# A change to a kernel

A Trainium2 kernel in Tile. Each change is traced through the code before it is run; then its result is given, and at the end why.

## The inputs

From the reference program:

~~~python
D_MODEL = 2048
BATCH = 1
SEQ = 256
DEPTH = 1
N_MEM = 256
NORM_EPS = 1e-6
SSD_WIDTH = D_MODEL // 2
SSD_HEAD_DIM = 64
SSD_HEADS = SSD_WIDTH // SSD_HEAD_DIM
SSD_GROUPS = 2
SSD_HEADS_PER_GROUP = SSD_HEADS // SSD_GROUPS
SSD_STATE = 128
SSD_CONV = 4
SSD_CHUNK = 128
SSD_CONV_DIM = SSD_WIDTH + 2 * SSD_GROUPS * SSD_STATE
SSD_IN = SSD_WIDTH + SSD_CONV_DIM + SSD_HEADS
RWKV_WIDTH = D_MODEL - SSD_WIDTH
RWKV_HEAD_DIM = 64
RWKV_HEADS = RWKV_WIDTH // RWKV_HEAD_DIM
RWKV_DECAY_RANK = 96
RWKV_AAA_RANK = 96
RWKV_GATE_RANK = 256
RWKV_IN = 3 * RWKV_WIDTH + RWKV_DECAY_RANK + RWKV_AAA_RANK + RWKV_GATE_RANK
RWKV_LN_EPS = 64e-5
MIX_WIDTH = SSD_WIDTH + RWKV_WIDTH
D_IN = SSD_IN + RWKV_IN
XATTN_HEADS = 4
XATTN_HEAD_DIM = D_MODEL // XATTN_HEADS
D_FF = 4 * D_MODEL
N_Q_HEADS = 16
N_KV_HEADS = 2
HEAD_DIM = 64
Q_PER_KV = N_Q_HEADS // N_KV_HEADS
WINDOW = 128
BLOCK = 128
ATTN_WIDTH = N_Q_HEADS * HEAD_DIM
KV_WIDTH = N_KV_HEADS * HEAD_DIM
SSM_GROUP = 16
def setup_inputs(seed=0):
    out = dict(first_inputs(seed))
    for name, value in second_inputs(seed + 1).items():
        if name != "x":
            out[name + "_2"] = value
    return out
def setup_inputs(seed=0):
    import zlib
    import numpy as np
    out = dict(_drawn_inputs(seed))
    spreads = {}
    factors = {'ssd_conv_b': 5.883,
     'ssd_norm_g': 4.377,
     'rwkv_w2': 6.392,
     'rwkv_a0': 3.647,
     'rwkv_k_k': 4.021,
     'rwkv_k_a': 2.707,
     'rwkv_ln_w': 7.649,
     'rwkv_ln_b': 8.0,
     'norm_x_g': 8.0,
     'norm_mem_g': 8.0,
     'norm_ffn_g': 2.973,
     'attn_norm_g_2': 6.805,
     'b_in_2': 4.392,
     'attn_sinks_2': 17.051,
     'ssm_a_re_2': 64.0,
     'ssm_a_im_2': 30.192,
     'ssm_log_dt_2': 37.48,
     'ssm_b_re_2': 41.376,
     'ssm_b_im_2': 46.216,
     'ssm_c_re_2': 42.456,
     'ssm_c_im_2': 42.584,
     'b_glu_2': 8.0,
     'ffn_norm_g_2': 3.642,
     'conv_b_2': 5.382,
     'final_norm_g_2': 7.755}
    for name, (base, spread) in spreads.items():
        noise = np.random.default_rng([zlib.crc32(name.encode()), seed]).standard_normal(out[name].shape)
        drawn = base * np.exp(spread * noise) if base else spread * noise
        out[name] = __import__('jax').numpy.asarray(drawn.astype(out[name].dtype))
    for name, factor in factors.items():
        out[name] = (out[name] * factor).astype(out[name].dtype)
    return out
~~~

## The kernel

This version passes the check below. Parts that the changes do not touch are left out, as marked.

~~~python
import math
from contextlib import ExitStack
import numpy as np
import concourse.bass as bass
import concourse.tile as tile
from concourse import mybir
from concourse._compat import with_exitstack
F32 = mybir.dt.float32
F32R = mybir.dt.float32r
I32 = mybir.dt.int32
AF = mybir.ActivationFunctionType
ALU = mybir.AluOpType
AX = mybir.AxisListType
P = 128
S = 256
D = 2048
EPS = 1e-6
K0 = math.exp(-0.5)
RAW, AHEAD = 3, 4
NG, NM, NX = 42, 35, 6
NT, T2, NTM, KB = 6, 6, 8, 3
NMM, NMB, NMC = 4, 5, 7
WIDE = {"w_in": 8, "w1": 16, "w2a": 4, "w2b": 4, "w2c": 2, "w_out2": 4, "w_up": 22, "w_da": 4, "w_db": 4}
LIVE, OL, LAT, XS = 4, 4, 0.28, 1.0
VM, VT, XM = 2, 1, 8
_rw = [(n, i) for i in range(8) for n in "krv"]
_sd = [("bc", i) for i in range(4)] + [("xs", i) for i in range(8)] + [("z", i) for i in range(8)]
IN_TILES = [("pw", 0), ("pa", 0), ("pg", 0), ("pg", 1)]
for _r, _s in zip(range(0, 24, 4), (None, 0, 4, 8, 12, 16)):
    IN_TILES += _rw[_r:_r + 4] + ([] if _s is None else _sd[_s:_s + 4])
def _blocks(widths, k):
    out, off = [], 0
    nk = k // P
    for w in widths:
        units, kc = [], 1024 // w
        for c in range(0, nk, kc):
            n = min(kc, nk - c)
            units.append((c, n, off))
            off += P * n * w
        out.append((w, units))
    return out, off
def _flat(w, widths):
    k = w.shape[0]
    nk = k // P
    parts, col = [], 0
    for width in widths:
        blk, kc = w[:, col:col + width].reshape(nk, P, width), 1024 // width
        for c in range(0, nk, kc):
            parts.append(np.ascontiguousarray(blk[c:c + kc].transpose(1, 0, 2)).reshape(-1))
        col += width
    return np.concatenate(parts)
CUT_D = [512] * 3 + [256, 128, 128]
CUT_IN = [512] + [256] * 20 + [512]
CUT_K = [256] * 8
CUT_O = [256] * 8
SEQ = [("w_in", range(len(CUT_IN))), ("wk", range(len(CUT_K))), ("wv", range(4)), ("w_outa", range(len(CUT_O))), ("w_outb", range(len(CUT_O))), ("wq", range(4)), ("wo", range(4)),
       ("w1", range(6)), ("w2a", range(4)), ("w1", range(6, 11)), ("w2b", range(4)),
       ("w1", range(11, 16)), ("w2c", range(4)), ("w_in2", range(12)), ("w_ba", range(4)),
       ("w_glu", range(2)), ("w_bs", range(4)), ("w_out2", range(4)), ("w_up", range(11)), ("w_da", range(4)),
       ("w_up", range(11, 22)), ("w_db", range(len(CUT_D)))]
WIDTHS = {
    "w_in": CUT_IN,
    "wk": CUT_K, "wv": [512] * 4, "w_outa": CUT_O, "w_outb": CUT_O, "wq": [512] * 4, "wo": [512] * 4,
    "w1": [512] * 16, "w2a": [512] * 4, "w2b": [512] * 4, "w2c": [512] * 4,
    "w_in2": [512] * 11 + [256],
    "w_glu": [512] * 2, "w_ba": [512] * 4, "w_bs": [512] * 4, "w_out2": [512] * 4,
    "w_up": [512] * 22, "w_da": [512] * 4, "w_db": CUT_D,
}
KDIM = {
    "w_in": D, "wk": D, "wv": D, "w_outa": 1024, "w_outb": 1024, "wq": D, "wo": D, "w1": D, "w2a": 3072, "w2b": 2560, "w2c": 2560,
    "w_in2": D, "w_glu": 512, "w_ba": 1024, "w_bs": 512, "w_out2": D, "w_up": D, "w_da": 2816, "w_db": 2816,
}
VECS = [
    ("norm_mix_g", 16), ("norm_mem_g", 16), ("norm_x_g", 16), ("norm_ffn_g", 16), ("final_norm_g", 16),
    ("attn_norm_g_2", 16), ("ffn_norm_g_2", 16), ("final_norm_g_2", 16),
    ("mu_pw", 1), ("mu_pa", 1), ("mu_pg", 2), ("mu_r", 8), ("mu_k", 8), ("mu_v", 8),
    ("w0", 8), ("a0", 8), ("k_k", 8), ("k_a", 8), ("r_k", 8), ("ln_w", 8), ("ln_b", 8),
    ("conv_w", 48), ("conv_b", 12), ("ssd_d", 8), ("ssd_norm_g", 8),
    ("b_q", 8), ("b_k", 1), ("b_v", 1), ("b_u", 4), ("b_ga", 16), ("b_gs", 16),
    ("a_re", 16), ("a_im", 16), ("log_dt", 16), ("ssm_d", 4), ("b_glu", 8),
    ("conv2_w", 132), ("conv2_b", 44),
    ("dt_bias", 16), ("a_log", 16), ("sinks", 16),
]
VOFF, _o = {}, 0
for _n, _c in VECS:
    VOFF[_n] = _o
    _o += _c
NVEC = _o
def _cols(v):
    v = np.asarray(v).reshape(-1)
    n = -(-v.size // P) * P
    if n != v.size:
        v = np.concatenate([v, np.zeros(n - v.size, v.dtype)])
    return v.reshape(-1, P).T
def _consts():
    i = np.arange(P)
    cc = {}
    cc["ident"] = np.eye(P)
    le = (i[:, None] <= i[None, :]).astype(np.float32)
    lt = (i[:, None] < i[None, :]).astype(np.float32)
    cc["mk"] = np.concatenate([le, lt], 1)
    bo = np.kron(np.eye(2), np.ones((64, 64)))
    cc["bones"] = bo
    cc["bone2"] = np.kron(np.eye(2), np.ones((64, 1)))
    s = np.arange(2 * P)
    dist = i[:, None] + P - s[None, :]
    cc["dist"] = np.where((dist >= 0) & (dist < P), dist, 1e33)
    slopes = (2.0 ** (-8.0 * np.arange(1, 17, dtype=np.float32) / 16)).astype(np.float32)
    cc["nslope"] = np.tile(-slopes[None, :], (P, 1))
    return {k: np.ascontiguousarray(v, dtype=np.float32) for k, v in cc.items()}
CONSTS = _consts()
COFF, _o = {}, 0
for _n, _v in CONSTS.items():
    COFF[_n] = _o
    _o += _v.shape[1]
NCONST = _o
def host(inputs):
    a = {k: np.asarray(v) for k, v in inputs.items()}
    sq = {k: (v[0] if v.ndim > 1 and v.shape[0] == 1 else v) for k, v in a.items()}
    out = {}
    def tok(x):
        return np.ascontiguousarray(x.T.reshape(16, P, S).transpose(1, 0, 2)).reshape(P, 16 * S)
    out["x"] = tok(sq["x"])
    out["mem"] = tok(sq["mem"])
    w = sq["w_in"]
    z = lambda n: np.zeros((D, n), w.dtype)
    rb = 2576
    tile_of = lambda o, i: w[:, o + i * P:o + (i + 1) * P]
    src = {"pg": rb + 3264, "r": rb, "k": rb + 1024, "v": rb + 2048, "bc": 2048, "xs": 1024, "z": 0}
    cols = [np.concatenate([w[:, rb + 3072:rb + 3168], w[:, 2560:2576], z(16)], 1),
            np.concatenate([w[:, rb + 3168:rb + 3264], z(32)], 1)]
    cols += [tile_of(src[n], i) for n, i in IN_TILES[2:]]
    out["w_in"] = _flat(np.concatenate(cols, 1), WIDTHS["w_in"])
    for n, src in (("wk", "xattn_wk"), ("wv", "xattn_wv"), ("wq", "xattn_wq"), ("wo", "xattn_wo"), ("w1", "ffn_w1"),
                   ("w_out2", "w_out_2"), ("w_bs", "w_branch_ssm_2")):
        out[n] = _flat(sq[src], WIDTHS[n])
    out["w_outa"] = _flat(sq["w_out"][:1024], WIDTHS["w_outa"])
    out["w_outb"] = _flat(sq["w_out"][1024:], WIDTHS["w_outb"])
    out["w2a"] = _flat(sq["ffn_w2"][:3072], WIDTHS["w2a"])
    out["w2b"] = _flat(sq["ffn_w2"][3072:5632], WIDTHS["w2b"])
    out["w2c"] = _flat(sq["ffn_w2"][5632:], WIDTHS["w2c"])
    hperm = np.concatenate([np.concatenate([np.arange(h * 64, h * 64 + 64), np.arange((h + 8) * 64, (h + 8) * 64 + 64)])
                            for h in range(8)])
    w = sq["w_in_2"]
    b = sq["b_in_2"]
    out["w_in2"] = _flat(np.concatenate([w[:, 1024:1792], w[:, hperm], w[:, 1792:]], 1), WIDTHS["w_in2"])
    g = sq["w_glu_2"]
    bg = sq["b_glu_2"]
    gl, bgl = [], []
    for i in range(4):
        for o in (0, 512):
            gl.append(g[:, o + i * P:o + (i + 1) * P])
            bgl.append(bg[o + i * P:o + (i + 1) * P])
    out["w_glu"] = _flat(np.concatenate(gl, 1), WIDTHS["w_glu"])
    out["w_ba"] = _flat(sq["w_branch_attn_2"][hperm], WIDTHS["w_ba"])
    w = sq["w_up_2"]
    cols = []
    for i in range(22):
        cols += [w[:, 5632 + 256 * i:5632 + 256 * (i + 1)], w[:, 256 * i:256 * (i + 1)]]
    out["w_up"] = _flat(np.concatenate(cols, 1), WIDTHS["w_up"])
    out["w_da"] = _flat(sq["w_down_2"][:2816], WIDTHS["w_da"])
    out["w_db"] = _flat(sq["w_down_2"][2816:], WIDTHS["w_db"])
    mu = sq["rwkv_mu"]
    rep = lambda v: np.tile(np.asarray(v).reshape(1, -1), (P, 1))
    cw = sq["ssd_conv_w"].reshape(4, 1536)
    cb = sq["ssd_conv_b"]
    xperm = np.concatenate([np.arange(1024, 1536), np.arange(0, 1024)])
    vec = {n: _cols(sq[n]) for n in ("norm_mix_g", "norm_mem_g", "norm_x_g", "norm_ffn_g", "final_norm_g", "attn_norm_g_2",
                                     "ffn_norm_g_2", "final_norm_g_2", "ssd_norm_g")}
    vec.update(
        mu_pw=_cols(mu[3072:3168]), mu_pa=_cols(mu[3168:3264]), mu_pg=_cols(mu[3264:3520]),
        mu_r=_cols(mu[:1024]), mu_k=_cols(mu[1024:2048]), mu_v=_cols(mu[2048:3072]),
        conv_w=np.concatenate([_cols(cw[j][xperm]) for j in range(4)], 1), conv_b=_cols(cb[xperm]),
        ssd_d=_cols(np.repeat(sq["ssd_d"], 64)),
        b_q=_cols(b[:1024][hperm]), b_k=_cols(b[1024:1152]), b_v=_cols(b[1152:1280]), b_u=_cols(b[1280:1792]),
        b_ga=_cols(b[1792:3840]), b_gs=_cols(b[3840:5888]),
        a_re=_cols(sq["ssm_a_re_2"]), a_im=_cols(sq["ssm_a_im_2"]), log_dt=_cols(np.repeat(sq["ssm_log_dt_2"], 64)),
        ssm_d=_cols(sq["ssm_d_2"]), b_glu=_cols(np.concatenate(bgl)),
        conv2_w=np.concatenate([_cols(sq["conv_w_2"][j]) for j in range(3)], 1), conv2_b=_cols(sq["conv_b_2"]),
        dt_bias=rep(sq["ssd_dt_bias"]), a_log=rep(sq["ssd_a_log"]), sinks=rep(sq["attn_sinks_2"]),
    )
    for n in ("w0", "a0", "k_k", "k_a", "r_k", "ln_w", "ln_b"):
        vec[n] = _cols(sq["rwkv_" + n])
    out["vec"] = np.ascontiguousarray(np.concatenate([vec[n] for n, _ in VECS], 1))
    out["cst"] = np.concatenate(list(CONSTS.values()), 1)
    lora = np.stack([np.pad(sq["rwkv_w2"], ((0, 32), (0, 0))), np.pad(sq["rwkv_a2"], ((0, 32), (0, 0))),
                     sq["rwkv_g2"][:P], sq["rwkv_g2"][P:]], 1)
    out["lora"] = np.ascontiguousarray(lora.reshape(P, 4, 8, P).transpose(2, 0, 1, 3)).reshape(8, P, 4 * P)
    out["eye32"] = np.ascontiguousarray(np.tile(np.eye(32, dtype=np.float32).reshape(1, -1), (P, 1)))
    bl = np.zeros((2, P, 4, P), np.float32)
    cl = np.zeros((2, P, 16, 32), np.float32)
    for r, (bn, cn) in enumerate((("ssm_b_re_2", "ssm_c_re_2"), ("ssm_b_im_2", "ssm_c_im_2"))):
        bb, cc = sq[bn], sq[cn]
        for gg in range(32):
            i, e = gg // 2, gg % 2
            bl[r, 32 * (i % 4) + 16 * e:32 * (i % 4) + 16 * e + 16, i // 4, 64 * e:64 * e + 64] = bb[gg].T
            cl[r, 64 * e:64 * e + 64, i, 16 * e:16 * e + 16] = cc[gg].T
    out["s5b"] = np.ascontiguousarray(bl.transpose(1, 0, 2, 3)).reshape(P, -1)
    out["s5c"] = np.ascontiguousarray(cl.transpose(1, 0, 2, 3)).reshape(P, -1)
    return out
class Meter:
    FIXED = {"pe": 0.03, "dve": 0.07, "act": 0.09, "pool": 0.1}
    RATE = {"pe": 0.00167, "dve": 0.00105, "act": 0.00085, "pool": 0.0018}
    def __init__(self):
        self.clk = dict.fromkeys(self.FIXED, 0.0)
        self.t = 0.0
    def now(self):
        return self.clk["pe"]
    def charge(self, kind, n, dtype=F32):
        cost = self.FIXED[kind] + self.RATE[kind] * n if dtype == F32 else 0.000419 * n
        start = max(self.clk[kind], self.now())
        self.clk[kind] = start + cost
        self.t = max(self.t, start) + cost + LAT
class Metered:
    def __init__(self, meter, kind, eng):
        self.meter, self.kind, self.eng = meter, kind, eng
    def __getattr__(self, name):
        f = getattr(self.eng, name)
        if name == "dma_start":
            return f
        def call(o, *a, **k):
            self.meter.charge(self.kind, math.prod(o.shape[1:]), a[0].dtype if name == "matmul" else F32)
            return f(o, *a, **k)
        return call
class Engines:
    def __init__(self, nc, meter):
        self.sync = nc.sync
        self.vector, self.scalar = Metered(meter, "dve", nc.vector), Metered(meter, "act", nc.scalar)
        self.gpsimd, self.tensor = Metered(meter, "pool", nc.gpsimd), Metered(meter, "pe", nc.tensor)
class Late:
    def __init__(self, items, start):
        self.items, self.start = items, start
    def __getitem__(self, k):
        return self.items[self.start + k]
class Rows(dict):
    def __init__(self, net):
        super().__init__()
        self.net = net
    def __missing__(self, name):
        while name not in self:
            assert self.net.sides
            self.net.step(True)
        return self[name]
class Net:
    def __init__(self, ctx, tc, io):
        self.meter = Meter()
        self.tc, self.nc, self.io, self.ctx = tc, Engines(tc.nc, self.meter), io, ctx
        pool = lambda name, bufs, **k: ctx.enter_context(tc.tile_pool(name=name, bufs=bufs, **k))
        self.cp = pool("const", 1)
        self.rawp = pool("raw", RAW)
        self.whp = pool("wh", AHEAD)
        self.wlp = pool("wl", AHEAD)
        self.gp = pool("g", NG)
        self.ap = pool("act", 16)
        self.mctx = ctx.enter_context(ExitStack())
        self.mp = self.mctx.enter_context(tc.tile_pool(name="m", bufs=NM, side="right"))
        self.tp = pool("tmp", NT)
        self.sp = pool("small", 8)
        self.banks(NMM, "a")
        self.ready, self.raws, self.nraw, self.nunit = [], {}, 0, 0
        self.units, self.dmas = [], []
        for name, blocks in SEQ:
            allb = _blocks(WIDTHS[name], KDIM[name])[0]
            for b in blocks:
                width, us = allb[b]
                for c0, n, off in us:
                    self.units.append((name, b, width, c0, n, off))
        self.sides, self.nside, self.busy = [], 0, {}
        self.ncell = 0
        self.R, self.C, self.outs = Rows(self), Rows(self), 0
    def banks(self, n, phase):
        if phase != "a":
            self.bankctx.close()
        self.bankctx = self.ctx.enter_context(ExitStack())
        pool = lambda name, bufs: self.bankctx.enter_context(self.tc.tile_pool(name=name + phase, bufs=bufs, space=bass.MemoryType.PSUM))
        if n < 7:
            self.ps, self.ps2, self.mmp = pool("ps", 6 - n), pool("pd", 1), pool("mm", n)
        else:
            self.ps, self.mmp = pool("ps", 8 - n), pool("mm", n)
    def g(self, name, dt=F32, shape=(P, S)):
        return self.gp.tile(list(shape), dt, tag="g", name=name)
    def m(self, name):
        return self.mp.tile([P, S], F32, tag="g", name=name)
    def tm(self, name):
        return self.tp.tile([P, S], F32, tag="tm", name=name, bufs=NTM)
    def t(self, name, dt=F32, shape=(P, S)):
        return self.tp.tile(list(shape), dt, tag="t", name=name)
    def t2(self, name):
        return self.t2p.tile([P, 512], F32, tag="t2", name=name)
    def pair(self, pl, name, dt=F32):
        return pl.tile([P, 2, S], dt, tag="p", name=name)
    def small(self, name, n, kind="s"):
        return self.sp.tile([P, n], F32, tag=f"{kind}{n}", name=name)
    def pst(self, name):
        return self.ps.tile([P, 512], F32, tag="ps", name=name)
    def pst2(self, name):
        t = self.ps2.tile([P, 2, 512], F32, tag="pd", name=name)
        return [t[:, 0], t[:, 1]]
    def tt(self, o, a, b, op, e=None):
        return (e or self.nc.vector).tensor_tensor(o, a, b, op=op)
    def mul(self, o, a, b, e=None):
        return self.tt(o, a, b, ALU.mult, e)
    def add(self, o, a, b, e=None):
        return self.tt(o, a, b, ALU.add, e)
    def sub(self, o, a, b, e=None):
        return self.tt(o, a, b, ALU.subtract, e)
    def stt(self, o, a, s, b, op0, op1):
        return self.nc.vector.scalar_tensor_tensor(o, a, s, b, op0=op0, op1=op1)
    def ts(self, o, a, s1, s2, op0, op1=ALU.bypass, e=None):
        return (e or self.nc.vector).tensor_scalar(o, a, s1, s2, op0=op0, op1=op1)
    def act(self, o, a, f, **k):
        return self.nc.scalar.activation(o, a, f, **k)
    def split(self, src, name, scale=None, pools=None):
        if pools is None or isinstance(pools, tuple):
            hi, lo = ((pl or self.gp).tile([P, S], F32R, tag="g", name=name + e) for e, pl in zip("hl", pools or (None, None)))
            out = hi, lo
        else:
            out = self.pair(pools, name, F32R)
            hi, lo = out[:, 0], out[:, 1]
        if scale is None:
            self.act(hi, src, AF.Copy)
            self.sub(lo, src, hi.bitcast(F32))
        else:
            self.act(hi, src, AF.Copy, scale=scale)
            self.stt(lo, src, scale, hi.bitcast(F32), ALU.mult, ALU.subtract)
        return out
    def beside(self, mms):
        for n, (o, a, b, first, last) in enumerate(mms):
            ins = self.nc.tensor.matmul(o, a, b, start=first, stop=last)
            if n:
                self.tc.keep_in_program_order(ins)
    def side(self, gen, hop=0.0):
        self.sides.append([self.meter.t, gen, hop])
    def step(self, force=False):
        mt, keep = self.meter, self.meter.t
        if force and self.sides:
            mt.clk["pe"] = min([e[0] for e in self.sides if e[0] > mt.now()], default=mt.now())
        for e in list(self.sides):
            if e[0] <= mt.now():
                mt.t = max(e[0], mt.now())
                try:
                    next(e[1])
                    e[0] = mt.t + e[2]
                except StopIteration:
                    self.sides.remove(e)
        mt.t = keep
    def limited(self, kind, n, gen):
        while self.busy.get(kind, 0) >= n:
            yield
        self.busy[kind] = self.busy.get(kind, 0) + 1
        yield from gen
        self.busy[kind] -= 1
    def drain(self):
        while self.sides:
            self.step(True)
    def fetch(self, upto, between=None):
        while self.nraw < min(upto, len(self.units)):
            dn, db, dw, dc, dm, off = self.units[self.nraw]
            raw = self.rawp.tile([P, 1024], F32, tag="raw", name=f"raw_{dn}_{db}_{dc}")
            src = self.io[dn][off:off + P * dm * dw].rearrange("(p f) -> p f", p=P)
            for a, b in self.pieces(self.nraw, dm, dw):
                self.nc.sync.dma_start(raw[:, a:b], src[:, a:b])
                if between:
                    between.pop()()
            self.raws[self.nraw] = raw
            self.nraw += 1
    def pieces(self, unit, m, width):
        return [(k * width, (k + 1) * width) for k in range(m)] if unit == 0 else [(0, m * width)]
    def prep(self, between=None):
# ... lines 370 to 374 left out
        raw = self.raws.pop(self.nunit)[:, :m * width]
        wh = self.whp.tile([P, 1024], F32R, tag="wh", name=f"wh_{name}_{b}_{c0}")[:, :m * width]
        wl = self.wlp.tile([P, 1024], F32R, tag="wl", name=f"wl_{name}_{b}_{c0}")[:, :m * width]
# ... lines 378 to 385 left out
    def gemm(self, name, acts, evac, blocks=None, moving_w=False, hook=None):
        nc, mt = self.nc, self.meter
        widths = WIDTHS[name]
        nk = KDIM[name] // P
        cnt = 0
        for blk in (range(len(widths)) if blocks is None else blocks):
            width = widths[blk]
            wide = blk < WIDE.get(name, 0)
            base = sum(widths[:blk]) // P
            nt = 2 if moving_w else width // P
            pss = [self.mmp.tile([P, 512], F32, tag="mm", name=f"mm_{name}_{blk}_{i}") for i in range(nt)]
            for c in range(0, nk, 1024 // width):
# ... lines 398 to 435 left out
                if hook:
                    hook(cnt)
                self.prep()
                cnt += 1
    def rsqrt_small(self, v, n, name, kind="s", e=None):
        nc = self.nc
# ... lines 442 to 455 left out
    def col_sums(self, acc, name, pt=None):
        pt = self.pst(name) if pt is None else pt
        accs = acc if isinstance(acc, list) else [acc]
        for c in range(2):
            for k, a in enumerate(accs):
                self.nc.tensor.matmul(pt[:, c:c + 1], a[:, c * P:(c + 1) * P], self.ones, start=k == 0, stop=k == len(accs) - 1)
        return pt
    def bcast(self, col, name, pt=None):
        pt = self.pst(name) if pt is None else pt
        for c in range(2):
            self.nc.tensor.matmul(pt[:, c * P:(c + 1) * P], col[:, c:c + 1].broadcast_to((P, P)), self.ident,
                                  start=True, stop=True)
        return pt[:, :S]
    def rms_col(self, acc, n, eps, name, pt=None, e=None):
        kind = "s" if pt is None else "n"
        pt = self.col_sums(acc, name + "ss") if pt is None else self.col_sums(acc, name, pt)
        v = self.small(name + "v", 2, kind)
        self.ts(v, pt[:, 0:2], 1.0 / n, eps, ALU.mult, ALU.add)
        return self.rsqrt_small(v, 2, name, kind, e)
    def norm_rows(self, acc, n, eps, name, wait=1):
        for _ in range(wait):
            yield
        pt = self.pst(name + "ss") if name == "in" else self.mmp.tile([P, 512], F32, tag="mm", name=name + "ss")
        self.C[name] = self.rms_col(acc, n, eps, name, pt, self.nc.gpsimd if name == "in" else None)
        if wait:
            yield
        self.R[name] = self.row(self.C[name], "row_" + name, pt[:, S:])
        yield
    def row(self, col, name, pt=None):
        r = self.rowp.tile([P, S], F32, tag="row", name=name)
        self.act(r, self.bcast(col, name + "b", pt), AF.Copy)
        return r
    def v(self, name, i=0, n=1):
        o = VOFF[name] + i
        return self.vec[:, o:o + n]
    def c(self, name, a=0, b=None):
        o = COFF[name]
        return self.cst[:, o + a:o + (CONSTS[name].shape[1] if b is None else b)]
    def shift_mix(self, ut, mu, i, out, rows=P):
        self.act(out, ut[:rows, 4:260], AF.Copy, scale=self.half["1-" + mu][:rows, i:i + 1])
        self.stt(out, ut[:rows, 3:259], self.v(mu, i)[:rows], out, ALU.mult, ALU.add)
    def utile(self, ps, rB, name):
        ut = self.up.tile([P, 260], F32, tag="u", name=name)
        self.nc.gpsimd.memset(ut[:, 0:4], 0.0)
        self.mul(ut[:, 4:260], ps, rB)
        return ut
    def rwkv_prep(self, i, ur, uk, uv, qd):
# ... lines 503 to 512 left out
        nc.sync.dma_start(lo, self.io["lora"][i][:, 0:S])
        lws = self.split(lo, f"lora{i}")
        yield
        pt = self.pst(f"wa{i}")
# ... lines 517 to 521 left out
        cs = self.csp.tile([P, 2, 129], F32, tag="cs", name=f"cs{i}")
        e1 = self.csp.tile([P, 2, 129], F32, tag="cs", name=f"e1{i}")
# ... lines 524 to 530 left out
        sc = self.scp.tile([P, 1], F32, tag="sc", name=f"sc{i}")
# ... lines 532 to 540 left out
        ka, be, al, rh = (self.g(f"{n}{i}") for n in ("ka", "be", "al", "rh"))
# ... lines 542 to 552 left out
        nn = self.nnp.tile([P, 4], F32, tag="nn", name=f"nn{i}")
# ... lines 554 to 581 left out
    def rwkv_inv(self, qn, qd):
        nc = self.nc
        gp = nc.gpsimd
        iv = lambda n: self.ivp.tile([P, 1024], F32, tag="iv", name=f"{n}{qn}")
# ... lines 586 to 597 left out
        L = iv("L")
        nc.vector.transpose(L, Dt)
        W = iv("W")
        T = self.ivp.tile([P, 256], F32, tag="ivt", name=f"T{qn}", bufs=1)
# ... lines 602 to 613 left out
        Q, M = iv("Q"), iv("M")
# ... lines 615 to 654 left out
    def rwkv_out(self, i, qd):
        nc = self.nc
        st = qd[i]
        ka, be, al, rh, vt, nn, inv = (st["ka"], st["be"], st["al"], st["rh"], st["vt"], st["nn"], qd["inv"])
# ... lines 659 to 664 left out
        kbt = self.gp.tile([P, S], F32, tag="kb", name=f"kbt{i}", bufs=KB)
# ... lines 666 to 714 left out
        nc.sync.dma_start(lo, self.io["lora"][i][:, S:])
        lws = self.split(lo, f"lorg{i}")
        bs = self.small(f"bs{i}", 24)
        mv = self.small(f"mv{i}", 8)
# ... lines 719 to 742 left out
    def ssd_conv(self, j, ps, rB):
        ut = self.utile(ps, rB, f"uc{j}")
        w = lambda tap: self.half["conv_w"][:, tap * 12 + j:tap * 12 + j + 1]
        y = self.tm(f"cv{j}")
        self.act(y, ut[:, 4:260], AF.Identity, scale=w(3), bias=self.half["conv_b"][:, j:j + 1])
        for tap in (2, 1, 0):
            self.stt(y, ut[:, 1 + tap:257 + tap], w(tap), y, ALU.mult, ALU.add)
        o = self.m(f"xbc{j}")
        self.silu2(o, y)
        return o
    def silu2(self, o, y):
        self.act(o, y, AF.Tanh)
        self.stt(o, o, 1.0, y, ALU.add, ALU.mult)
    def ssd(self, u0):
        nc = self.nc
        s1 = self.ssdp
        sm = lambda n, k=32: s1.tile([P, k], F32, tag=n, name="ssd_" + n)
# ... lines 760 to 793 left out
        csh, csl, one = (s1.tile([P, k], F32R, tag=n, name="ssd_" + n) for n, k in (("csh", S), ("csl", S), ("one", 16)))
# ... lines 795 to 807 left out
        cb = s1.tile([P, 4, P], F32, tag="cb", name="cbm")
# ... lines 809 to 887 left out
    def sq_acc(self, acc, src, first, scale=None, e=None):
        kw = {} if scale is None else {"scale": scale}
        sq = acc if first else self.tm("sq")
        self.act(sq, src, AF.Square, **kw)
        if not first:
            self.add(acc, acc, sq, e)
    def hilo(self, o, a, b, first=True, last=True):
        (ah, al), (bh, bl) = a, b
        for q, (x, y) in enumerate(((ah, bh), (ah, bl), (al, bh))):
            self.nc.tensor.matmul(o, x, y, start=first and q == 0, stop=last and q == 2)
    def halves(self, hi, lo, src):
        self.act(hi, src, AF.Copy)
        self.sub(lo, src, hi.bitcast(F32))
        return hi, lo
    def xattn(self, h):
        nc = self.nc
        scale = 512 ** -0.5
        ks = [self.split(self.kT[4 * h + j], f"ks{h}{j}", pools=self.ap) for j in range(4)]
        yield
        pt = self.pst(f"sc{h}")
# ... lines 908 to 925 left out
        ph, pl = self.halves(*(self.t2p.tile([P, 2, S], F32R, tag="t2", name=f"pT{h}{e}") for e in "hl"),
                             pt.rearrange("p (a m) -> p a m", a=2))
        vs = [[self.halves(*(self.tp.tile([P, S], F32R, tag="tm", name=f"vs{h}{mt}{a}{e}", bufs=NTM) for e in "hl"), self.vtok[h][mt][a])
               for a in range(2)] for mt in range(2)]
        yield
        for j in range(0, 4, 2):
# ... lines 932 to 936 left out
            for jj in range(2):
                self.oT[4 * h + j + jj] = self.split(pt[:, jj * S:(jj + 1) * S], f"o{h}{j + jj}", pools=self.ap)
            yield
    def swa(self, i):
# ... lines 941 to 988 left out
        self.beside([(pt[h64(h), P:S], self.v2[:, h64(h)], t1[:, h], True, False) for h in range(2)]
                    + [(pt[h64(h), P:S], self.v2[:, P + 64 * h:P + 64 * h + 64], t1[:, 2 + h], False, True) for h in range(2)]
                    + [(pt[h64(h), :P], self.v2[:, h64(h)], t0[:, h * P:(h + 1) * P], True, True) for h in range(2)])
        self.at2[i] = self.split(pt[:, :S], f"at{i}")
        yield
    def cell(self, name, dt=F32):
        if self.ncell % 16 == 0:
            self.cells = self.g(f"cells{self.ncell // 16}")
        o = 16 * (self.ncell % 16)
        self.ncell += 1
        c = self.cells[:, o:o + 16]
        return c if dt == F32 else c.bitcast(dt)
    def exp_exact(self, x):
        T = self.cell
# ... lines 1003 to 1022 left out
    def s5_setup(self):
        nc = self.nc
        T = self.cell
        are, aim, ldt = self.v("a_re", 0, 16), self.v("a_im", 0, 16), self.v("log_dt", 0, 16)
# ... lines 1027 to 1086 left out
        self.s5mag = self.s5p.tile([P, 16], F32, tag="mag", name="mag")
# ... lines 1088 to 1091 left out
        self.czr = self.s5p.tile([P, 16, 32], F32, tag="czr", name="czr")
        self.czi = self.s5p.tile([P, 16, 32], F32, tag="czi", name="czi")
# ... lines 1094 to 1107 left out
        for b in range(2):
            c = self.s5p.tile([P, 16, 16], F32, tag=f"ct{b}", name=f"ct{b}")
            s = self.s5p.tile([P, 16, 16], F32, tag=f"st{b}", name=f"st{b}")
# ... lines 1111 to 1138 left out
        tmp = lambda n: self.tm(f"{n}{i}")
# ... lines 1140 to 1148 left out
    def s5(self):
# ... lines 1150 to 1153 left out
        for qd in range(4):
            uh, ul = self.split(self.u2[qd], f"u2s{qd}")
            bh, bl = self.s5b
            y = self.t(f"s5y{qd}")
# ... lines 1158 to 1166 left out
                    w = pair(pts[d])
                    ct, sn = (a.unsqueeze(1) for a in nxt)
                    nxt = self.s5_table(i0 + d + 1) if i0 + d < 15 else None
                    t1, t2 = pair(self.t2(f"r1_{i0 + d}")), pair(self.t2(f"r2_{i0 + d}"))
                    self.mul(t1, w, b2(ct))
                    self.mul(t2, w, b2(sn))
                    tabs.append((ct, sn))
                    turned.append((t1, t2))
                yield
                for d in range(2):
                    i = i0 + d
                    (ct, sn), (t1, t2) = tabs[d], turned[d]
                    self.add(t1[:, 0], t1[:, 0], t2[:, 1])
                    self.sub(t1[:, 1], t1[:, 1], t2[:, 0])
                    xi = pair(self.t2(f"xi_{i}"))
                    mg = self.s5mag[:, i:i + 1].broadcast_to((P, S))
                    for a in range(2):
                        nc.vector.tensor_tensor_scan(xi[:, a], mg, t1[:, a], 0.0, op0=ALU.mult, op1=ALU.add)
                    self.mul(t1, xi, b2(ct))
                    self.mul(t2, xi, b2(sn))
                    self.sub(t1[:, 0], t1[:, 0], t2[:, 1])
                    self.add(t1[:, 1], t1[:, 1], t2[:, 0])
                    rot.append(t1)
                    yield
                py = self.pst(f"py{qd}{e0}")
                self.beside([(py[32 * e:32 * e + 32, :S], cz[:, 4 * qd + e], rot[e - e0][:, a], a == 1, a == 0)
                             for a, cz in ((1, self.czi), (0, self.czr)) for e in (e0 + 1, e0)])
                r = slice(32 * e0, 32 * e0 + 64)
                self.stt(y[r], self.u2[qd][r], self.v("ssm_d", qd)[r], py[r, :S], ALU.mult, ALU.add)
                yield
            self.act(y, y, AF.Gelu)
            self.gl[qd] = self.split(y, f"gl{qd}")
            yield
@with_exitstack
def tile_net(ctx, tc, io, out):
    m = Net(ctx, tc, io)
    nc = m.nc
    pool = lambda name, bufs: ctx.enter_context(tc.tile_pool(name=name, bufs=bufs))
    m.rowp = pool("row", 2)
    m.t2p = pool("t2", T2)
    m.vec = m.cp.tile([P, NVEC], F32, tag="vec", name="vec")
    m.cst = m.cp.tile([P, NCONST], F32, tag="cst", name="cst")
    m.ident = m.c("ident")
    m.ones = m.cp.tile([P, 1], F32, tag="ones", name="ones")
    m.onesf = m.cp.tile([P, P], F32, tag="onesf", name="onesf")
    nc.gpsimd.memset(m.ones, 1.0)
    nc.gpsimd.memset(m.onesf, 1.0)
    R, C = m.R, m.C
    mixctx = ExitStack()
    mpool = lambda name, bufs: mixctx.enter_context(tc.tile_pool(name=name, bufs=bufs))
    m.csp = mpool("cs", 4)
    m.ivp = mpool("iv", 3)
    m.ssdp = mpool("ssd", 1)
    m.scp = mpool("sc", 6)
    m.nnp = mpool("nn", 8)
    m.up = mpool("u", 5)
    class Source:
        def __init__(self, src, gain, name, early):
            self.src, self.gain, self.name, self.early = src, gain, name, early
            self.acts, self.acc, self.raw = [None] * 16, m.m("acc" + name), {}
        def load(self, k):
            if k < 16:
                self.raw[k] = xt = (m.m if self.early else m.tm)(f"{self.name}{k}")
                nc.sync.dma_start(xt, io[self.src][:, k * S:(k + 1) * S])
        def split(self, k):
            if k < 16:
                xt = self.raw.pop(k)
                self.acts[k] = m.split(xt, f"{self.name}s{k}", scale=self.gain[:, k:k + 1], pools=m.ap)
                m.sq_acc(self.acc, xt, k == 0, e=nc.gpsimd)
                if k == 15:
                    m.side(m.norm_rows(self.acc, D, EPS, self.name, 0))
    gmix = m.cp.tile([P, 16], F32, tag="gmix", name="gmix")
    xs = Source("x", gmix, "in", True)
    ms = None
    more = (k for k in range(2, 16))
    loads = lambda n: [xs.load(k) for _, k in zip(range(n), more)]
    warm = m.cp.tile([P, 1], F32, tag="warm", name="warm")
    m.act(warm, m.ones, AF.Copy)
    first = lambda: (xs.load(0), nc.sync.dma_start(gmix, io["vec"][:, VOFF["norm_mix_g"]:VOFF["norm_mix_g"] + 16]))
    m.fetch(1, [lambda: xs.load(1), first])
    loads(2)
    m.fetch(2)
    loads(2)
    m.fetch(3)
    loads(2)
    xs.split(0)
    m.prep([lambda: None, lambda: xs.split(1)])
    loads(2)
    xs.split(2)
    xs.split(3)
    m.prep()
    loads(2)
    xs.split(4)
    xs.split(5)
    m.prep()
    m.half = {}
    def halves():
        for n, w in (("w0", 8), ("a0", 8), ("k_a", 8), ("conv_w", 48), ("conv_b", 12)):
            m.half[n] = t = m.cp.tile([P, w], F32, tag="half_" + n, name="half_" + n)
            m.ts(t, m.v(n, 0, w), 0.5, None, ALU.mult, e=nc.gpsimd)
        for n, w in (("mu_pw", 1), ("mu_pa", 1), ("mu_pg", 2), ("mu_r", 8), ("mu_k", 8), ("mu_v", 8)):
            m.half["1-" + n] = t = m.cp.tile([P, w], F32, tag="1-" + n, name="om_" + n)
            m.ts(t, m.v(n, 0, w), -1.0, 1.0, ALU.mult, ALU.add, e=nc.gpsimd)
    def hook_in(cnt):
        nonlocal ms
        if cnt == 2:
            nc.sync.dma_start(m.cst, io["cst"])
            m.bones = m.cp.tile([P, P], F32R, tag="bones", name="bonesr")
            m.act(m.bones, m.c("bones"), AF.Copy)
        if cnt == 3:
            nc.sync.dma_start(m.vec, io["vec"])
            halves()
        if cnt < 8:
            for k in (2 * cnt + 6, 2 * cnt + 7):
                xs.split(k)
            loads(2)
        j = cnt - 88
        if j == -2:
            ms = Source("mem", m.v("norm_mem_g", 0, 16), "mem", False)
        if j >= -2:
            for k in (2 * j + 4, 2 * j + 5):
                ms.load(k)
        if j >= 0:
            for k in (2 * j, 2 * j + 1):
                ms.split(k)
    m.mix = [None] * 16
    m.xbc, m.zs, m.pg = [], [], [None, None]
    us, quarters = {}, {}
    def quarter(q, qd):
        while len([1 for i in (2 * q, 2 * q + 1) if "bon" in qd.get(i, {})]) < 2:
            yield
        while m.outs < 2 * (q - 1):
            yield
        yield from m.limited("inv", 1, m.rwkv_inv(q, qd))
        for i in (2 * q, 2 * q + 1):
            m.side(m.limited("out", OL, m.rwkv_out(i, qd)))
    def evac_in(n, ps):
        rB = R["in"]
        kind, i = IN_TILES[n]
        if kind == "pw":
            u0 = m.utile(ps, rB, "u0")
            d = m.tm("pwm")
            m.shift_mix(u0, "mu_pw", 0, d[:96], rows=96)
            m.act(d[:96], d[:96], AF.Tanh)
            m.th = m.halves(*(m.mp.tile([P, S], F32R, tag="g", name="th" + e)[:96] for e in "hl"), d[:96])
            m.side(m.ssd(u0), XS)
        elif kind == "pa":
            u = m.utile(ps, rB, "upa")
            d = m.tm("pam")
            m.shift_mix(u, "mu_pa", 0, d[:96], rows=96)
            m.pa = m.halves(*(m.mp.tile([P, S], F32R, tag="g", name="pa" + e)[:96] for e in "hl"), d[:96])
        elif kind == "pg":
            u = m.utile(ps, rB, f"upg{n}")
            d = m.tm("pgm")
            m.shift_mix(u, "mu_pg", i, d)
            m.act(d, d, AF.Tanh, scale=0.5)
            m.ts(d, d, 0.5, 0.5, ALU.mult, ALU.add)
            m.pg[i] = m.split(d, f"pg{i}", pools=(m.mp, m.mp))
        elif kind in "krv":
            us[kind, i] = m.utile(ps, rB, f"u{kind}{i}")
            if kind == "v":
                qd = quarters.setdefault(i // 2, {})
                prep = m.rwkv_prep(i, us.pop(("r", i)), us.pop(("k", i)), us.pop(("v", i)), qd)
                next(prep)
                m.side(prep)
                if i % 2:
                    m.side(quarter(i // 2, qd))
        elif kind == "z":
            z, zh = m.m(f"z{i}"), m.tm(f"zh{i}")
            m.stt(zh, ps, 0.5, rB, ALU.mult, ALU.mult)
            m.silu2(z, zh)
            m.zs.append(z)
        else:
            m.xbc.append(m.ssd_conv(i if kind == "bc" else 4 + i, ps, rB))
    m.gemm("w_in", xs.acts, evac_in, hook=hook_in)
    xs = None
    m.kT = [None] * 16
    def evac_k(n, ps):
        m.kT[n] = m.m(f"kT{n}")
        m.mul(m.kT[n], ps, R["mem"])
    m.gemm("wk", ms.acts, evac_k)
    m.vtok = [[None, None] for _ in range(4)]
    def evac_v(blk, mt, ps):
        tl = []
        for a in range(2):
            o = (m.m if blk < VM else m.tm if blk == VT else m.g)(f"v{blk}{mt}{a}")
            m.ts(o, ps[:, a * S:(a + 1) * S], C["mem"][:, mt:mt + 1], None, ALU.mult)
            tl.append(o)
        m.vtok[blk][mt] = tl
    mix, xin, freed = [None] * 16, [None] * 16, 0
    def hook_wv(cnt):
        nonlocal freed
        if cnt >= 24:
            freed = cnt - 23
    def mix_split():
        for k in range(16):
            while m.mix[k] is None or freed < 1 + k // 2:
                yield
            mix[k] = m.split(m.mix[k], f"mix{k}", pools=m.ap)
            if k % 2:
                yield
    m.side(mix_split())
    m.gemm("wv", ms.acts, evac_v, moving_w=True, hook=hook_wv)
    ms = None
    late = tc.keep_in_program_order
    def hook_oa(cnt):
        for n in range(2 * cnt, min(2 * cnt + 2, 16)):
            xin[n] = (m.m if n < XM else m.g)(f"xin{n}")
            ins = nc.sync.dma_start(xin[n], io["x"][:, n * S:(n + 1) * S])
            late(ins)
    def evac_oa(n, ps):
        m.add(xin[n], xin[n], ps)
    m.gemm("w_outa", mix, evac_oa, hook=hook_oa)
    x = None
    def open_x():
        nonlocal x
        m.drain()
        mixctx.close()
        x = pool("x", 1).tile([P, 16, S], F32, tag="x", name="xres")
    def after(n, gvec, accs, name, nxt):
        nxt[n] = m.split(x[:, n], f"{name}{n}", scale=gvec, pools={"xu": m.ap, "xa": (None, m.mp if n < 8 else None)}.get(name, m.mp))
        for acc, sc in accs:
            m.sq_acc(acc, x[:, n], n == 0, sc)
    xa, acc1 = [None] * 16, m.g("acc1")
    def evac_o1(n, ps):
        if n == 0:
            open_x()
        m.add(x[:, n], xin[n], ps)
        xin[n] = None
        after(n, m.v("norm_x_g", n), [(acc1, None)], "xa", xa)
    m.gemm("w_outb", Late(mix, 8), evac_o1)
    mix = m.mix = None
    m.banks(NMB, "b")
    m.side(m.norm_rows(acc1, D, EPS, "x"))
    m.qT, m.oT = [None] * 16, [None] * 16
    def evac_q(n, ps):
        t = m.t(f"qT{n}")
        m.mul(t, ps, R["x"])
        m.qT[n] = m.split(t, f"qs{n}")
        if n % 4 == 3:
            m.side(m.xattn(n // 4))
# ... lines 1408 to 1410 left out
    def evac_wo(n, ps):
        if n == 0:
            m.qT = m.kT = m.vtok = None
            m.mctx.close()
            m.mp = ctx.enter_context(tc.tile_pool(name="mb", bufs=16, side="right"))
        m.add(x[:, n], x[:, n], ps)
        after(n, m.v("norm_ffn_g", n), [(acc2, None)], "xf", xf)
    m.gemm("wo", m.oT, evac_wo)
    m.oT = None
    def ffn_norm():
        yield from m.norm_rows(acc2, D, EPS, "ffn")
        rr = m.rowp.tile([P, S], F32, tag="row", name="row2sq")
        m.mul(rr, R["ffn"], R["ffn"])
        R["ffn2"] = rr
        yield
        yield from m.s5_setup()
    s5ctx = ExitStack()
    m.s5p = s5ctx.enter_context(tc.tile_pool(name="s5p", bufs=1))
    m.s5b = [m.s5p.tile([P, 2, 4, P], F32R, tag=f"s5b{e}", name=f"s5b{e}") for e in "hl"]
    for a in range(2):
        raw = m.t2(f"s5braw{a}")
# ... lines 1432 to 1436 left out
    fa = m.sp.tile([P, 16], F32, tag="fa", name="fa", bufs=1)
    late(m.mul(fa, m.v("final_norm_g", 0, 16), m.v("attn_norm_g_2", 0, 16)))
    xb, acc3, acc4 = [None] * 16, m.g("acc3"), m.g("acc4")
    for b0, b1, w2 in ((0, 6, "w2a"), (6, 11, "w2b"), (11, 16, "w2c")):
        hid = [None] * (4 * (b1 - b0))
        end = b1 == 16
        def evac_1(n, ps):
            z, t = m.t(f"z{n}"), m.t(f"zz{n}")
            m.act(z, ps, AF.Relu)
            m.stt(t, ps, 0.0, z, ALU.max, ALU.mult)
            hid[n - 4 * b0] = m.split(t, f"hid{n}", pools=m.ap if n - 4 * b0 < 16 else None)
        def evac_2(n, ps):
            t = m.t(f"f{n}")
            m.mul(t, ps, R["ffn2"])
            m.add(x[:, n], x[:, n], t)
            if end:
                after(n, fa[:, n:n + 1], [(acc3, None), (acc4, m.v("final_norm_g", n))], "xb", xb)
        m.gemm("w1", xf, evac_1, blocks=range(b0, b1))
        if end:
            xf = None
# ... lines 1457 to 1474 left out
    bq8 = m.sp.tile([P, 8], F32, tag="bq8", name="bq8", bufs=1)
    late(m.ts(bq8, m.v("b_q", 0, 8), 0.125, None, ALU.mult))
    bgh = m.sp.tile([P, 32], F32, tag="bgh", name="bgh", bufs=1)
    late(m.ts(bgh, m.v("b_ga", 0, 32), 0.5, None, ALU.mult))
    bglh = m.sp.tile([P, 8], F32, tag="bglh", name="bglh", bufs=1)
# ... lines 1480 to 1500 left out
            def vtr():
                yield
                pt = m.pst("v2")
                for c in range(2):
                    nc.tensor.transpose(pt[:, c * P:(c + 1) * P], vb[:, c * P:(c + 1) * P], m.ident)
                m.v2 = m.g("v2t")
                m.act(m.v2, pt[:, :S], AF.Copy)
# ... lines 1508 to 1521 left out
    def evac_glu(n, ps):
        if n % 2 == 0:
            pend[0] = t = m.t(f"gv{n}")
            m.ts(t, ps, m.v("b_glu", n), None, ALU.add)
        else:
            t = m.t(f"gg{n}")
            m.act(t, ps, AF.Tanh, scale=0.5, bias=bglh[:, n:n + 1])
            m.stt(t, t, 1.0, pend[0], ALU.add, ALU.mult)
            ss[n // 2] = m.split(t, f"ss{n}", scale=0.5)
    def evac_ba(n, ps):
        m.stt(sg[n], sg[n], 1.0, ps, ALU.add, ALU.mult)
    mg = [None] * 16
    def evac_bs(n, ps):
        m.stt(sg[16 + n], sg[16 + n], 1.0, ps, ALU.add, ALU.mult)
        m.add(sg[n], sg[n], sg[16 + n])
        mg[n] = m.split(sg[n], f"mg{n}", scale=0.5, pools=m.mp)
    m.gemm("w_ba", m.at2, evac_ba)
    m.gemm("w_glu", m.gl, evac_glu)
# ... lines 1540 to 1542 left out
    m.hx = pool("hx", NX)
    m.banks(NMC, "c")
    m.gemm("w_bs", ss, evac_bs)
    sg = ss = None
    xu, acc5 = [None] * 16, m.g("acc5")
    def evac_o2(n, ps):
        m.stt(x[:, n], x[:, n], m.v("final_norm_g", n), R["r3"], ALU.mult, ALU.mult)
        m.add(x[:, n], x[:, n], ps)
        after(n, m.v("ffn_norm_g_2", n), [(acc5, None)], "xu", xu)
    m.gemm("w_out2", mg, evac_o2)
    mg = None
    m.side(m.norm_rows(acc5, D, EPS, "up"))
# ... lines 1555 to 1557 left out
    for half in range(2):
        hid = [None] * 22
        def evac_up(n, ps):
# ... lines 1561 to 1570 left out
            else:
# ... lines 1572 to 1574 left out
                m.mul(t, t, y)
                hid[j % 22] = m.split(t, f"hd{n}", pools=m.mp if j % 22 < 16 else m.hx)
        def evac_d(n, ps):
            m.add(x[:, n], x[:, n], ps)
            if half:
                if n < 15:
                    m.sq_acc(acc6, x[:, n], n == 0)
                else:
                    m.act(sq6, x[:, n], AF.Square)
                m.act(x[:, n], x[:, n], AF.Copy, scale=m.v("final_norm_g_2", n))
        m.gemm("w_up", xu, evac_up, blocks=range(11 * half, 11 * half + 11))
        if half:
            xu = None
        m.gemm("w_da" if half == 0 else "w_db", hid, evac_d)
    r6 = m.bcast(m.rms_col([acc6, sq6], D, EPS, "r6"), "row6")
    for a, b in [(0, 1), (1, 2)] + [(k, k + 2) for k in range(2, 16, 2)]:
# ... lines 1591 to 1593 left out
def kernel(**inputs):
# ... lines 1595 to 1598 left out
    for name, a in host(inputs).items():
        arrays[f"in_{name}_dram"] = a
        io[name] = nc.dram_tensor(f"in_{name}_dram", a.shape, mybir.dt.from_np(a.dtype), kind="ExternalInput").ap()
    out = nc.dram_tensor("out_0_dram", (P, 16 * S), F32, kind="ExternalOutput").ap()
# ... lines 1603 to 1608 left out
~~~

## The check

Each version is built for the chip and then run in the instruction-level simulator with its race detector on. The run must end, and the outputs must be finite and agree with the reference within bounds. A version can fail by a data race, a semaphore race, a deadlock, NaN or inf, wrong values, a read of memory that it has not written, or a refusal by the build. The simulator fills memory that was never written with NaN and refuses most reads of bytes that still belong to an earlier tile. Tile gives a tile its slot at its first write; tiles of one tag take their slots in the order in which the code first writes them, while other ready work may be reordered; a deadlock over slots is found when the kernel is built.

## Change 1, to the kernel above

~~~diff
--- before.py
+++ after.py
@@ -19,8 +19,8 @@
 RAW, AHEAD = 3, 4
 NG, NM, NX = 42, 35, 6
 NT, T2, NTM, KB = 6, 6, 8, 3
-NMM, NMB, NMC = 4, 5, 7
-WIDE = {"w_in": 8, "w1": 16, "w2a": 4, "w2b": 4, "w2c": 2, "w_out2": 4, "w_up": 22, "w_da": 4, "w_db": 4}
+NMM, NMB, NMC = 3, 5, 7
+WIDE = {"w_in": 15, "w1": 16, "w2a": 4, "w2b": 4, "w2c": 2, "w_out2": 4, "w_up": 22, "w_da": 4, "w_db": 4}
 LIVE, OL, LAT, XS = 4, 4, 0.28, 1.0
 VM, VT, XM = 2, 1, 8
 _rw = [(n, i) for i in range(8) for n in "krv"]
@@ -50,8 +50,8 @@
         col += width
     return np.concatenate(parts)
 CUT_D = [512] * 3 + [256, 128, 128]
-CUT_IN = [512] + [256] * 20 + [512]
-CUT_K = [256] * 8
+CUT_IN = [512] + [128] * 40 + [256] * 2
+CUT_K = [256] + [128] * 14
 CUT_O = [256] * 8
 SEQ = [("w_in", range(len(CUT_IN))), ("wk", range(len(CUT_K))), ("wv", range(4)), ("w_outa", range(len(CUT_O))), ("w_outb", range(len(CUT_O))), ("wq", range(4)), ("wo", range(4)),
        ("w1", range(6)), ("w2a", range(4)), ("w1", range(6, 11)), ("w2b", range(4)),
@@ -256,7 +256,7 @@
         self.mp = self.mctx.enter_context(tc.tile_pool(name="m", bufs=NM, side="right"))
         self.tp = pool("tmp", NT)
         self.sp = pool("small", 8)
-        self.banks(NMM, "a")
+        self.banks(4, "a")
         self.ready, self.raws, self.nraw, self.nunit = [], {}, 0, 0
         self.units, self.dmas = [], []
         for name, blocks in SEQ:
@@ -1269,6 +1269,8 @@
             m.ts(t, m.v(n, 0, w), -1.0, 1.0, ALU.mult, ALU.add, e=nc.gpsimd)
     def hook_in(cnt):
         nonlocal ms
+        if cnt == 7:
+            m.banks(NMM, "n")
         if cnt == 2:
             nc.sync.dma_start(m.cst, io["cst"])
             m.bones = m.cp.tile([P, P], F32R, tag="bones", name="bonesr")
@@ -1280,14 +1282,14 @@
             for k in (2 * cnt + 6, 2 * cnt + 7):
                 xs.split(k)
             loads(2)
-        j = cnt - 88
+        j = cnt - 92
         if j == -2:
             ms = Source("mem", m.v("norm_mem_g", 0, 16), "mem", False)
-        if j >= -2:
-            for k in (2 * j + 4, 2 * j + 5):
+        if j >= -1:
+            for k in range(4 * j + 4, 4 * j + 8):
                 ms.load(k)
         if j >= 0:
-            for k in (2 * j, 2 * j + 1):
+            for k in range(4 * j, 4 * j + 4):
                 ms.split(k)
     m.mix = [None] * 16
     m.xbc, m.zs, m.pg = [], [], [None, None]
~~~

### Trace

1. The diff, hunk by hunk.
- Constants: `NMM` 4 to 3, and `WIDE["w_in"]` 8 to 15. These touch the PSUM pools `ps`, `pd`, `mm` and the flag `wide`.
- `CUT_IN` and `CUT_K`: narrower blocks. These touch unit counts, `cnt`, `nt`, `base` and the host layout.
- `Net.__init__`: `self.banks(4, "a")`, the same value as before.
- `hook_in`: `m.banks(NMM, "n")` at `cnt == 7` closes `psa`, `pda`, `mma` and opens `psn`, `pdn`, `mmn`.
- `hook_in`: `j = cnt - 92`, four loads and four splits a trip. These touch tag `tm` (`NTM` = 8), pool `ap` (tag `p`, 16 slots), `accmem` and `norm_rows("mem")`.

2. Layout. `CUT_IN` sums to 512 + 5120 + 512 = 6144 = 48 × 128. `IN_TILES` holds 4 + 24 + 20 = 48. `CUT_K` sums to 256 + 1792 = 2048. `_flat` and `_blocks` both take `WIDTHS`, so host and device offsets agree. At width 128, `kc` = 8, two units a block, each 128 × 8 × 128 elements, filling `raw` [P, 1024].

3. Counting `cnt` in `w_in`. Block 0 has 16/2 = 8 units, cnt 0..7. Blocks 1..40 have 2 each, cnt 8..87. Blocks 41 and 42 have 4 each, cnt 88..91 and 92..95. The total is 96. In the passing code it was 8 + 80 + 8 = 96, with the last block at 88..95, which matches the old constant 88. The new 92 is again the start of the last block.

4. The mem loop by hand. j = -2 (cnt 90) creates `ms`. j = -1 loads 0..3. j = 0 loads 4..7 and splits 0..3. j = 1 loads 8..11 and splits 4..7. j = 2 loads 12..15 and splits 8..11. j = 3 asks for loads 16..19, skipped by `if k < 16`, and splits 12..15. Every `self.raw.pop(k)` follows its load, and `k == 15` starts `norm_rows` at cnt 95.

5. Do `ap` slots free in time? All 16 hold `xs.acts`. Unit j of the last block covers c = 4j..4j+3, and the hook stands at the end of that trip, after the unit's work. The split of mem k takes the slot of x chunk k, whose last reader is that unit's matmul, already traced. No split waits on a later matmul through `ap`.

6. Does `tm` starve? At j = 0 eight mem tiles are written before the first split, and `sq_acc` for k = 1 then writes a ninth tile, `self.tm("sq")`. It needs a slot. `mem0` is released once `split(0)` and its Square into `acc` finish (`sq = acc if first`, no `tm` tile). Those need the `ap` slot of x chunk 0, freed by the matmuls at cnt 92. So `sq1` gets its slot, and `mem1` and `sq1` both free afterwards. At j = 1, tiles 4..7 and 8..11 are live, again eight, and split 4 is not first: `sq4` is a ninth tile, written after loads 8..11 in tag order. `mem4` is released only after all its readers finish, and one of them is `self.act(sq, src, AF.Square)`, which writes `sq4`.

7. Following that. Tag order of first writes: mem0..3, mem4..7, sq1, sq2, sq3, mem8..11, sq4..7, mem12..15, sq8.. After j = 0 finishes, mem0..3 and sq1..3 are released, and mem4..7 hold four slots. Loads 8..11 take the other four. All `NTM` = 8 slots are then taken. `sq4` needs a slot:
- mem4 is released only after the Square that writes sq4.
- mem5..7 wait on sq5..7, which are first written after sq4.
- mem8..11 wait on sq8..11, later still.

No slot can free. Reordering does not help, since sq4 is first written only after mem11 in tag order, and when mem11 has its slot, mem4..11 are all unreleased. Is the `Source` really on `tm`? `Source("mem", ..., False)` gives `early` False, so `load` uses `m.tm`, and `m.sq_acc(self.acc, xt, k == 0, e=nc.gpsimd)` uses `self.tm("sq")`: same pool `tp`, same tag, `bufs=NTM`. The cycle is closed on printed lines alone.

8. The old loop for comparison. At j = 1 it loaded 6, 7 and then split 2, 3, so mem2..7 were live: six tiles, leaving two slots for `sq`. The peak requirement was 7 of 8 and is now 9 of 8. Other `tm` users in that window, such as `zh` in `evac_in`, only add demand.

9. The bank switch at cnt 7. `banks(3, "n")` opens 3 + 2 + 3 = 8 banks, which fits. `xs.split(15)` ran at cnt 4 (k = 14, 15), so `norm_rows("in")` was started then with wait 0. Its `self.pst("inss")` comes from `psa` if stepped before cnt 7 and from `psn` otherwise. The close comes after the last unit's work in that trip. Where `evac` reads block 0's four `pss` tiles of `mma`, before or after the hook, lies in the left-out lines of `gemm`. The builder's handling of a read after a pool close is not shown either. This point stays undecided by the printed code.

10. Three `mm` slots afterwards. `w_in`, `wk`, `w_outa` and `w_outb` now need nt of 1 or 2, and `wv` has `moving_w`, so nt = 2. Each is within 3. `norm_rows("mem")` takes one more `mm` tile (`self.mmp.tile`) beside the two of `wk` block 0 or `w_in` block 42, which makes 3. `banks(NMB, "b")` precedes `wq`, whose nt = 4 fits in 5. The use of `wide` for blocks 0..14 is left out. No SBUF size changes.

11. Weighing. Step 7 gives a slot cycle on tag `tm` at cnt 93 that holds on every schedule: eight live mem tiles, each with a reader that needs a ninth slot. A deadlock over slots is found at build, before any simulation, so it precedes any race or stale read. The only rival is a refusal during tracing from the pool close of step 9, which is possible but rests on unseen lines. The forecast is a deadlock reported by the build.

Verdict before the run: it deadlocks (chance of passing: 6 in 100).

### Result

The version deadlocked.

~~~text
DeadlockException: Deadlock detected!
Tile sq_4466 (needed by I-4467, InstActivation from kernel.py::223) is waiting for a slot of tag 'tm' of pool 'tmp' (bufs=8); all of that tag's slots are held by mem10_4459, mem11_4461, mem4_4356, mem5_4358, mem6_4360, mem7_4362, mem8_4455, mem9_4457.
Tile wh_wk_1_0_4773 (needed by I-4775, InstTensorCopy from kernel.py::223) is waiting for a slot of tag 'wh' of pool 'wh' (bufs=4); all of that tag's slots are held by wh_wk_0_0_4489, wh_wk_0_12_4724, wh_wk_0_4_4575, wh_wk_0_8_4650.
Tile mm_wk_0_1_4655 (needed by I-4668, InstMatmult from kernel.py::223) is waiting for a slot of tag 'mm' of pool 'mmn' (bufs=3); all of that tag's slots are held by mm_w_in_42_0_4324, mm_w_in_42_1_4325, mm_wk_0_0_4654.
Tile raw_wk_2_8_4836 (needed by I-4837, InstDMACopy from kernel.py::362) is waiting for a slot of tag 'raw' of pool 'raw' (bufs=3); all of that tag's slots are held by raw_wk_1_0_4648, raw_wk_1_8_4722, raw_wk_2_0_4771.
If the tiles on a line above must be live at the same time, raise bufs= for their tag or give some of them another tag.
  line 1605, in kernel: with tile.TileContext(nc, schedule_with_timeline_sim=True) as tc:
~~~

## Trying a fix

Step 7 found this fault: `sq_4466` is its `sq4`, and the eight holders of tag `tm` are mem4 to mem11. The other three lines follow it. The four splits must precede the four loads in each trip, which keeps the batch size and `NTM`.

~~~diff
--- before.py
+++ after.py
@@ -1286,10 +1286,10 @@
         if j == -2:
             ms = Source("mem", m.v("norm_mem_g", 0, 16), "mem", False)
+        if j >= 0:
+            for k in range(4 * j, 4 * j + 4):
+                ms.split(k)
         if j >= -1:
             for k in range(4 * j + 4, 4 * j + 8):
                 ms.load(k)
-        if j >= 0:
-            for k in range(4 * j, 4 * j + 4):
-                ms.split(k)
     m.mix = [None] * 16
     m.xbc, m.zs, m.pg = [], [], [None, None]
~~~

When `sq4` is first written, only mem4 to mem7 are unsplit, so slots remain for `sq`; the next four loads follow, still one trip ahead. Each pop still has its load. The remaining risks are ones the deadlock hid: the bank switch inside the first block of `gemm`, and `memss` sharing three `mm` slots with two tiles of `wk`. Both rest partly on left-out lines, but tracing already got past the switch, so a pass is likely. Chance of passing: 77 in 100.

The patched version passed the check.

The pass confirms that the slot cycle was the fault and that no second one hid behind it; the patched version was not run on a chip. The patch cures the fault without a larger `bufs`; a load that finds all eight slots taken waits for an earlier tile whose release does not depend on that load. It keeps the four-a-trip batches and the bank switch, and gives up placing each trip's loads ahead of its splits. The word "must" in the try is too strong: a larger `bufs` for tag `tm`, or a tag of its own for one kind of tile, would also break this cycle, as the message suggests, but neither was run. The bank switch and the new widths were not tested alone.

## Why change 1 failed

A tile keeps its slot until its last reader has finished, and a reader that writes a scratch tile of the same tag needs one slot more. The first rule is Tile's; the second comes from `load` and `sq_acc`, which both draw on tag `tm`. Before the change, loading two and splitting two kept six mem tiles and one `sq` tile within `NTM` = 8.

On a chip. The build stops while the instructions are being ordered, so no program exists and nothing reaches a chip.

The trace in hindsight. Steps 6, 7 and 8 decided it and hold: step 6 brought in the scratch tile, step 7 closed the cycle, and step 8 gave the count that had kept the earlier loop safe. Step 9 left the pool close at `cnt == 7` open, because it rests on left-out `gemm` lines. The patched version keeps `m.banks(NMM, "n")` and passes, so the check accepts it. It also keeps three `mm` slots, so the message's `mmn` line was no separate fault, in line with step 10.

To carry over. When a change deepens a load-ahead loop whose readers write a scratch tile of the same tag, take each scratch tile in turn. Count the earlier tiles of that tag whose release waits for it or for something that must come after it, and add the scratch tile itself. That total has to stay within `bufs`, on the second trip as well as the first. A tile that can be released without the scratch tile, as `mem0` can on the first trip, does not count.
